# A change to a kernel

A Trainium2 kernel in Tile for eight cores. Each change is traced through the code before it is run; then its result is given, and at the end why.

## The inputs

From the reference program:

~~~python
D_MODEL = 2048
BATCH = 1
SEQ = 512
DEPTH = 1
HG_HEADS = 8
HG_HEAD_DIM = 128
HG_WIDTH = HG_HEADS * HG_HEAD_DIM
ML_HEADS = 4
ML_QK_DIM = 128
ML_V_DIM = 256
ML_QK_WIDTH = ML_HEADS * ML_QK_DIM
ML_V_WIDTH = ML_HEADS * ML_V_DIM
ML_CONV = 4
CHUNK = 64
D_FF = 5632
FFN_CONV = 3
EPS = 1e-6
SPLIT_SIZES = (HG_WIDTH, HG_WIDTH, HG_WIDTH, HG_WIDTH, 2 * ML_QK_WIDTH, ML_V_WIDTH, ML_V_WIDTH, ML_HEADS, ML_HEADS, D_MODEL, D_MODEL)
IN_WIDTH = sum(SPLIT_SIZES)
FG_OFFSET = sum(SPLIT_SIZES[:8])
kernel_name = "hybrid_hgrn2_mlstm_convffn_block"
_drawn_inputs = setup_float32
def setup_float32(seed: int = 0) -> dict:
    key = jax.random.key(0)
    ks = jax.random.split(key, 24)
    f32 = jnp.float32
    def nrm(k, shape, scale):
        return jax.random.normal(k, shape, f32) * scale
    def gains(k, shape):
        return 1.0 + nrm(k, shape, 0.05)
    b_in = nrm(ks[6], (DEPTH, IN_WIDTH), 0.02)
    b_in = b_in.at[:, FG_OFFSET:FG_OFFSET + ML_HEADS].add(jnp.linspace(3.0, 6.0, ML_HEADS, dtype=f32))
    return {
        "x": nrm(ks[0], (BATCH, SEQ, D_MODEL), 1.0),
        "norm_mix_pre": gains(ks[1], (DEPTH, D_MODEL)),
        "norm_mix_post": gains(ks[2], (DEPTH, D_MODEL)),
        "norm_ffn_pre": gains(ks[3], (DEPTH, D_MODEL)),
        "norm_ffn_post": gains(ks[4], (DEPTH, D_MODEL)),
        "w_in": nrm(ks[5], (DEPTH, D_MODEL, IN_WIDTH), D_MODEL ** -0.5),
        "b_in": b_in,
        "hg_lb_logits": nrm(ks[7], (DEPTH + 1, HG_WIDTH), 0.1),
        "hg_norm": gains(ks[8], (DEPTH, HG_WIDTH)),
        "ml_conv_w": nrm(ks[9], (DEPTH, ML_CONV, 2 * ML_QK_WIDTH), ML_CONV ** -0.5),
        "ml_conv_b": nrm(ks[10], (DEPTH, 2 * ML_QK_WIDTH), 0.02),
        "ml_norm": gains(ks[11], (DEPTH, ML_V_WIDTH)),
        "w_up_a": nrm(ks[12], (DEPTH, HG_WIDTH, D_MODEL), HG_WIDTH ** -0.5),
        "w_up_b": nrm(ks[13], (DEPTH, ML_V_WIDTH, D_MODEL), ML_V_WIDTH ** -0.5),
        "w_out": nrm(ks[14], (DEPTH, D_MODEL, D_MODEL), D_MODEL ** -0.5),
        "ffn_w_gate": nrm(ks[15], (DEPTH, D_MODEL, D_FF), D_MODEL ** -0.5),
        "ffn_w_up": nrm(ks[16], (DEPTH, D_MODEL, D_FF), D_MODEL ** -0.5),
        "ffn_conv_w": nrm(ks[17], (DEPTH, FFN_CONV, D_FF), FFN_CONV ** -0.5),
        "ffn_conv_b": nrm(ks[18], (DEPTH, D_FF), 0.02),
        "ffn_w_down": nrm(ks[19], (DEPTH, D_FF, D_MODEL), D_FF ** -0.5),
    }
def setup_float32(seed=0):
    import zlib
    import numpy as np
    out = dict(_drawn_inputs(seed))
    spreads = {}
    factors = {'hg_lb_logits': 6.629, 'ml_conv_b': 6.63, 'ffn_conv_b': 4.901}
    for name, (base, spread) in spreads.items():
        noise = np.random.default_rng([zlib.crc32(name.encode()), seed]).standard_normal(out[name].shape)
        drawn = base * np.exp(spread * noise) if base else spread * noise
        out[name] = __import__('jax').numpy.asarray(drawn.astype(out[name].dtype))
    for name, factor in factors.items():
        out[name] = (out[name] * factor).astype(out[name].dtype)
    return out
def setup_inputs():
    return {k: jnp.asarray(v).astype(jnp.bfloat16) for k, v in setup_float32(0).items()}
~~~

## The kernel

This version passes the check below. Parts that the changes do not touch are left out, as marked.

~~~python
import numpy as np
from concourse import bass, mybir
BF = mybir.dt.bfloat16
F32 = mybir.dt.float32
ALU = mybir.AluOpType
ACT = mybir.ActivationFunctionType
AX = mybir.AxisListType
ALL = ("core_a", "core_b", "hbm")
EPS = 1e-6
D = 2048
T = 512
H = 256
K1 = 1024
def input_shard_spec():
    return {
        "norm_mix_post": (None, ALL),
        "norm_ffn_pre": (None, ALL),
        "norm_ffn_post": (None, ALL),
        "hg_lb_logits": (None, ALL),
        "hg_norm": (None, ALL),
        "ml_norm": (None, ALL),
        "w_up_a": (None, None, ALL),
# ... lines 23 to 30 left out
def _tables():
    i = np.arange(128)
    le = (i[:, None] <= i[None, :])
    maskbig = np.where(le, 0.0, 1e4)
    hgmask = (le & (i[:, None] // 64 == i[None, :] // 64)).astype(np.float64)
    sel = np.zeros((8, 16))
    for r in range(8):
        sel[r, 0:8] = (np.arange(8) // 2 == r // 2)
        sel[r, 8:12] = (np.arange(4) == r // 2)
        sel[r, 12:16] = (np.arange(4) == r // 2)
    big = np.concatenate([le.astype(np.float64), maskbig, hgmask], axis=1)
    return np.eye(128, dtype=np.float32), big.astype(np.float32), sel.astype(np.float32)
def kernel(tc, ins, outs):
    nc = tc.nc
    V, S, PE, G, SP = nc.vector, nc.scalar, nc.tensor, nc.gpsimd, nc.sync
# ... lines 46 to 53 left out
    GROUPS = [list(range(8))]
    with (
        tc.sbuf_pool(name="P", bufs=1) as P,
        tc.sbuf_pool(name="C", bufs=1) as C,
        tc.psum_pool(name="ps", bufs=4) as PS,
        tc.manual_schedule(),
    ):
        def at(off_k, shape, dt, name):
            return P.tile(shape, dt, name=name, offset=int(off_k * K1))
        def region(lo, hi):
            pos = [lo * K1]
            def alloc(shape, dt, name):
                n = int(np.prod(shape[1:])) * (4 if dt == F32 else 2)
                t = P.tile(shape, dt, name=name, offset=int(pos[0]))
                pos[0] += -(-n // 32) * 32
                assert pos[0] <= hi * K1, name
                return t
            return alloc
# ... lines 72 to 98 left out
        RX = region(0, 16)
        RU = region(176, 190.6)
        RV = region(36.5, 40)
        ident_f = C.tile([128, 128], F32, name="ident_f")
        big = C.tile([128, 384], F32, name="big")
        tri, maskbig = big[:, 0:128], big[:, 128:256]
        ident = C.tile([128, 128], BF, name="ident")
        ones_bf = C.tile([128, 128], BF, name="ones_bf")
        hgmask = C.tile([128, 128], mybir.dt.uint16, name="hgmask")
        ones_f = C.tile([128, 128], F32, name="ones_f")
        mhalf = C.tile([128, 8], F32, name="mhalf")
        epsc = C.tile([128, 1], F32, name="epsc")
        sel = C.tile([128, 16], F32, name="sel")
        prow1 = C.tile([38, 128], BF, name="prow1")
        prowf = at(172, [4, 704], BF, "prowf")
        pf = C.tile([128, 80], F32, name="pf")
        bivb = C.tile([128, 520], BF, name="bivb")
        g3b = C.tile([128, 256], BF, name="g3b")
        ld = lambda dst, src: SP.dma_start(out=dst, in_=src)
        XS = 1280
# ... lines 119 to 128 left out
        def big_ld(dst, src, depth=2):
            i = SP.dma_start(out=dst, in_=src)
            for o in paced[-depth:][:1] * (len(paced) >= depth) + hold:
                tc.add_manual_dep(i.ins, o.ins.name,
                                  mybir.DependencyInfo(mybir.DependencyClass.Sync, mybir.DependencyReason.DATA))
            hold.clear()
            paced.append(i)
# ... lines 136 to 179 left out
        def rsq(dst, src, n, scale):
            V.tensor_scalar(dst, src, scale, EPS, ALU.mult, ALU.add)
            G.tensor_tensor(out=dst, in0=dst, in1=mhalf[:, 0:n], op=ALU.pow)
        nsem = [0]
        def send(cc, dst, src):
            sem = cc.sems[nsem[0]]
            nsem[0] += 1
            inc = cc.remote_dma_broadcast_einops(dst, src, remote_sem=sem, repeat="R p f -> S p R f")
            cc.wait_inc(sem, inc, acquire=[dst])
        hsl = [slice(0, H), slice(H, T)]
        ssr = [C.tile([128, 8, 2], F32, name=f"ssr{i}") for i in range(2)]
        strec = [C.tile([128, 8, 6], F32, name=f"strec{i}") for i in range(2)]
        rxr = C.tile([64, 8, 2], F32, name="rxr")
        rbx = at(151, [128, T], BF, "rbx")
        def tok(p, n0=0, n1=T):
            V.tensor_tensor(p, p, rbx[:, n0:n1], ALU.mult)
        hqb = C.tile([128, 1], F32, name="hqb")
        rxs = C.tile([128, 4, 2], F32, name="rxs")
        sga = C.tile([128, 2, T], BF, name="sga")
        sgb = C.tile([128, 2, T], BF, name="sgb")
        xoT = C.tile([128, 2, T], BF, name="xoT")
        uu = [u_a, None]
        W1 = region(0, 16)
        def mm16(p, W, c0, n0, n1, k0=0, k1=16):
            for k in range(k0, k1):
                if n1 - n0 == T:
                    PE.matmul(p[:].rearrange("p (h t) -> p h t", h=2), W[:, k, c0:c0 + 128], hT[:, :, k, :],
                              start=(k == 0), stop=(k == 15))
                else:
                    PE.matmul(p[:], W[:, k, c0:c0 + 128], hT[:, n0 // H, k, :], start=(k == 0), stop=(k == 15))
        def h_tok(j, k):
            return hT[:, j // 2, k, (j % 2) * 128:(j % 2) * 128 + 128]
        def proj(W, c0, n0, n1, tag="mm"):
            p = PS.tile([128, n1 - n0], F32, name="pp", tag=tag)
            mm16(p, W, c0, n0, n1)
            return p
        def gate_half(W, dst, col, hh, blocks):
            for b in blocks:
                p = proj(W, b * 128, hh * H, (hh + 1) * H)
                tok(p[:], hh * H, hh * H + H)
                S.activation(dst[:, b, hsl[hh]], p[:], ACT.Sigmoid, bias=pf[:, col + b:col + b + 1])
        qab = {}
        def up_part(hh, b):
            sl = hsl[hh]
            qa = PS.tile([128, H], F32, name="qa", tag="mm")
            for r in range(8):
                PE.matmul(qa[:], Wua[:, r, b * 128:(b + 1) * 128], yrec[:, r, 0, sl], start=(r == 0), stop=(r == 7))
            qb = PS.tile([128, H], F32, name="qb", tag="mm")
            for r in range(8):
                PE.matmul(qb[:], Wub[:, r, b * 128:(b + 1) * 128], yrec[:, r, 1, sl], start=(r == 0), stop=(r == 7))
            qab[hh, b] = qa, qb
        def up_merge(cc, hh, b):
            sl = hsl[hh]
            qa, qb = qab[hh, b]
            i = 2 * hh + b
            V.tensor_tensor(m1[b][:], qa[:], sga[:, b, sl], ALU.mult)
            V.tensor_tensor(m2[b][:], qb[:], sgb[:, b, sl], ALU.mult)
            V.tensor_tensor(mg[i][:], m1[b][:], m2[b][:], ALU.add)
            send(cc, mrec[:, :, b, sl], mg[i][:])
        def wout_half(cc, hh, blocks=(0, 1)):
            sl = hsl[hh]
            for b in blocks:
                p = PS.tile([128, H], F32, name="pmo", tag="mm")
# ... lines 243 to 251 left out
        def wout_stats(cc, hh):
            pst = PS.tile([128, 6], F32, name="pst", tag="ra", bufs=2)
            for jj in range(2):
                for s in (0, 2, 1):
                    for b in range(2):
                        PE.matmul(pst[:, jj * 3 + s:jj * 3 + s + 1], sqs[b][:, s, jj * 128:(jj + 1) * 128],
                                  ones_bf[:, 0:1], start=(b == 0), stop=(b == 1))
            V.tensor_copy(stt[hh][:], pst[:])
            send(cc, strec[hh][:], stt[hh][:])
        def stats(hh):
            h2 = slice(2 * hh, 2 * hh + 2)
            V.tensor_reduce(st6[:], strec[hh][:].rearrange("p r s -> p s r"), AX.X, ALU.add)
            s3 = st6[:].rearrange("p (j s) -> p j s", s=3)
            rsq(r1[:, h2], s3[:, :, 0], 2, 1.0 / D)
            diags(r1, dg1, hh)
            bcast(dg1, r1b, hh)
            V.tensor_tensor(t2[:], s3[:, :, 2], r1[:, h2], ALU.mult)
            V.scalar_tensor_tensor(t2[:], s3[:, :, 1], 2.0, t2[:], ALU.mult, ALU.add)
            V.tensor_tensor(t2[:], t2[:], r1[:, h2], ALU.mult)
            V.tensor_tensor(t2[:], t2[:], rxs[:, h2, 1], ALU.add)
            rsq(r2[:, h2], t2[:], 2, 1.0 / D)
        def diags(rc, dg, hh):
            for jj in range(2):
                c = rc[:, 2 * hh + jj:2 * hh + jj + 1]
                V.tensor_scalar(dg[jj][:], ident_f[:], c, None, ALU.mult)
                if len(dg) == 4:
                    V.scalar_tensor_tensor(dg[2 + jj][:], ident_f[:], c, dg[jj][:], ALU.mult, ALU.subtract)
        def bcast(dg, rb, hh):
            pb = PS.tile([128, 2, 128], F32, name="pb", tag="ra", bufs=2)
            n = len(dg)
            for jj in range(2):
                for i in range(jj, n, 2):
                    PE.matmul(pb[:, jj, :], ones_bf[:], dg[i][:], start=(i == jj), stop=(i >= n - 2))
            S.copy(rb[:, hsl[hh]], pb[:].rearrange("p j t -> p (j t)"))
        def make_u(cc, hh):
            sl = hsl[hh]
            for b in range(2):
                V.tensor_tensor(x2T[:, b, sl], mo1[:, b, sl], r1b[:, sl], ALU.mult)
                V.tensor_tensor(x2T[:, b, sl], x2T[:, b, sl], xoT[:, b, sl], ALU.add)
                uop.append(V.tensor_scalar(us[hh][:, b, :], x2T[:, b, sl], pf[:, 36 + b:37 + b], None, ALU.mult))
                send(cc, uu[hh][:, :, b, :], us[hh][:, b, :])
# ... lines 293 to 296 left out
        ) as cc:
            warm = PS.tile([128, 128], F32, name="warm", tag="ro", bufs=2)
            def keep_warm(n):
                for _ in range(n):
                    PE.matmul(warm[:], ones_bf[:], ones_bf[:], start=True, stop=True)
            ssp = C.tile([64, 2], F32, name="ssp")
            sspd = C.tile([64, 2], F32, name="sspd")
            rx2 = C.tile([64, 2], F32, name="rx2")
            dgx = at(174, [64, 8, 64], BF, "dgx")
            dg1 = [C.tile([128, 128], BF, name=f"dg1{j}") for j in range(2)]
            def xnorm():
                S.activation(junk[0:64, 0:1152], xow[:, 0:1152], ACT.Square, accum_out=ssp[:, 0:1])
                V.scalar_tensor_tensor(junk[0:64, 1152:], xow[:, 1152:], 1.0, xow[:, 1152:], ALU.mult, ALU.mult,
                                       accum_out=ssp[:, 1:2])
                V.tensor_scalar(sspd[:], ssp[:], 1.0 / D, EPS, ALU.mult, ALU.add, accum_out=rx2[:, 0:1])
                V.tensor_tensor(rx2[:, 1:2], ssp[:, 0:1], ssp[:, 1:2], ALU.add)
                G.tensor_tensor(out=rx2[:, 0:1], in0=rx2[:, 0:1], in1=mhalf[0:64, 0:1], op=ALU.pow)
                send(cc, rxr[:], rx2[:])
            def xev(dst, src, k, eng):
                if eng == "a":
                    S.activation(dst, src, ACT.Copy, scale=pf[:, k:k + 1])
                else:
                    V.tensor_scalar(dst, src, pf[:, k:k + 1], None, ALU.mult)
            def xtr0(k):
                pt = PS.tile([128, H], BF, name="pt", tag=("ra", "ro")[k % 2], bufs=2)
                for j in range(2):
                    PE.transpose(pt[:, j * 128:(j + 1) * 128], xt[j][:, k * 128:(k + 1) * 128], ident[:])
                xev(hT[:, 0, k, :], pt[:], k, "va"[k % 2])
            def xtr1(j, i):
                pt = PS.tile([128, 2, 128], BF, name="pt", tag=("ra", "ro")[i % 2], bufs=2)
                for c in range(2):
                    k = 2 * i + c
                    PE.transpose(pt[:, c, :], xt[j][:, k * 128:(k + 1) * 128], ident[:])
                for c in range(2):
                    xev(h_tok(j, 2 * i + c), pt[:, c, :], 2 * i + c, "avavavav"[i])
            def xrb():
                G.tensor_tensor(out=dgx[:], in0=ident[0:64, 0:64].rearrange("p (o t) -> p o t", o=1).broadcast_to([64, 8, 64]),
                                in1=rxr[:, :, 0:1].broadcast_to([64, 8, 64]), op=ALU.mult)
                for c in range(2):
                    G.tensor_copy(rxs[64 * c:64 * c + 64], rxr[:].rearrange("p (j c) s -> p j c s", c=2)[:, :, c, :])
            def xrb_mm():
                pb = PS.tile([128, T], F32, name="pb", tag="ra", bufs=2)
                PE.matmul(pb[:], ones_bf[0:64, :], dgx[:].rearrange("p r t -> p (r t)"), start=True, stop=True)
                S.copy(rbx[:], pb[:])
            keep_warm(30)
            pfp = PS.tile([128, 72], BF, name="pfp", tag="ro", bufs=2)
            PE.transpose(pfp[:, 0:16], prow1[0:16, :], ident[0:16, 0:16])
            V.tensor_copy(pf[:, 0:16], pfp[:, 0:16])
            keep_warm(6)
            pga = [PS.tile([128, H], F32, name="pga", tag="mm") for _ in range(2)]
            LAG = 8
# ... lines 348 to 358 left out
            pqk = PS.tile([128, T], F32, name="pqk", tag="mm")
# ... lines 360 to 373 left out
            pfp2 = PS.tile([128, 72], BF, name="pfp2", tag="ro", bufs=2)
            PE.transpose(pfp2[:, 0:38], prow1[:], ident[0:38, 0:38])
            V.tensor_copy(pf[:, 16:38], pfp2[:, 16:38])
            lbc = C.tile([128, 3], F32, name="lbc")
            dl = C.tile([128, 1], F32, name="dl")
# ... lines 379 to 409 left out
            g8 = C.tile([128, 4, 8], F32, name="g8")
            gt = C.tile([128, 4, 2], F32, name="gt")
# ... lines 412 to 418 left out
            def i_mm(j):
                pi.append(PS.tile([128, 128], F32, name="pi", tag="mm"))
                for k in range(16):
                    PE.matmul(pi[j][:], h_tok(j, k), Wiv[:, k, 0:128], start=(k == 0), stop=(k == 15))
            def v_mm(j, k0=0, k1=16):
                if k0 == 0:
                    pv[j] = PS.tile([128, 136], F32, name="pv", tag="mm")
                for k in range(k0, k1):
                    PE.matmul(pv[j][:], h_tok(j, k), Wiv[:, k, 128:264], start=(k == 0), stop=(k == 15))
            def tok_evac(dst, p, j, c0, c1):
                V.scalar_tensor_tensor(dst, p, rxs[:, j, 0:1], bivb[:, c0:c1], ALU.mult, ALU.add)
            def i_evac(j):
                tok_evac(iv[:, j, 0:128], pi[j][:], j, 0, 128)
            def v_evac(j):
                tok_evac(iv[:, j, 128:256], pv[j][:, 0:128], j, 128, 256)
            def g8_evac(j):
                tok_evac(g8[:, j, :], pv[j][:, 128:136], j, 256, 264)
            p = proj(Wf, 0, 0, T)
            tok(p[:])
            V.tensor_tensor(qk1[:], acq[:], sgc[:], ALU.mult)
            send(cc, qkrec[:], qk1[:])
            S.activation(sgf[:], p[:], ACT.Sigmoid, bias=pf[:, 17:18])
            kk_op = V.tensor_scalar(kk[:], sgf[:], lbc[:, 2:3], lbc[:, 1:2], ALU.mult, ALU.add)
            hold.append(kk_op)
            big_ld(Wog[:, :, 128:256], win[:, :, bass.ds(pid * 128 + 3072, 128)])
            ld(xo[:], x_d.rearrange("(j p) d -> p j d", p=128)[:, :, bass.ds(pid * 256, 256)])
            ld(g3b[:], ins["norm_ffn_post"][0:1, :].broadcast_to([128, 256]))
            SP.dma_start(out=qkT[:], in_=qkrec[:, bass.ds(head * 2, 2), :])
            big_ld(Wgb[:], win[:, :, bass.ds(pid * 256 + 9224, 256)])
            big_ld(Wua[:], kview("w_up_a", 0, 256))
            big_ld(Wub[:], kview("w_up_b", 0, 256))
            S.activation(sgf[:], sgf[:], ACT.Ln, scale=lbc[:, 1:2], bias=lbc[:, 0:1])
            i_mm(0)
            pff = PS.tile([128, 24], BF, name="pff", tag="ro", bufs=2)
            for i in range(6):
                w = 128 if i < 5 else 64
                PE.transpose(pff[0:w, 4 * i:4 * i + 4], prowf[:, i * 128:i * 128 + w], ident[0:4, 0:4])
            i_evac(0)
            V.tensor_copy(pf[:, 40:60], pff[:, 0:20])
            V.tensor_copy(pf[0:64, 60:64], pff[0:64, 20:24])
            for j in range(1, 4):
                i_mm(j)
                i_evac(j)
                if j == 1:
                    V.tensor_tensor_scan(bcum[:], reset[:], sgf[:], 0.0, ALU.mult, ALU.add)
                    S.activation(expn[:], bcum[:], ACT.Exp, scale=-1.0)
                    S.activation(expb[:], bcum[:], ACT.Exp)
            for j in range(2):
                v_mm(j)
                g8_evac(j)
                v_evac(j)
                if j == 0:
                    V.tensor_tensor(ki[:], kk[:], expn[:], ALU.mult)
                    V.tensor_tensor(ke[:], ki[:].rearrange("p (n c) -> p n c", c=64),
                                    ebv[:, :, 63:64].broadcast_to([128, 8, 64]), ALU.mult)
            V.tensor_copy(hgmask[:], big[:, 256:384])
            g1 = C.tile([128, 4], F32, name="g1")
            lnw = C.tile([128, 1], F32, name="lnw")
            ebase = C.tile([128, 4], F32, name="ebase")
            V.memset(ebase[:], float(np.e))
            S.activation(lnw[:], ones_f[:, 0:1], ACT.Ln)
            v_mm(2)
            g8_evac(2)
            v_evac(2)
            Wout = at(152, [128, 16, 256], BF, "Wout")
            for c in range(0, 16, 4):
                big_ld(Wout[:, c:c + 4, :], kview("w_out", 0, 256)[:, c:c + 4, :])
            v_mm(3, 0, 7)
            pk = PS.tile([128, 4, 128], BF, name="pk", tag="ro", bufs=2)
            for i in range(4):
                PE.transpose(pk[:, i, :], kef[:, i * 128:(i + 1) * 128], ident[:])
            S.copy(kz[0:64, :, 0, :], pk[0:64])
            S.copy(kz[64:128, :, 1, :], pk[64:128])
            v_mm(3, 7, 16)
            g8_evac(3)
            lf = C.tile([128, 4], F32, name="lf")
            lfc = C.tile([128, 5], F32, name="lfc")
            V.memset(lfc[:, 0:1], 0.0)
            Bc = C.tile([128, 4], F32, name="Bc")
            ac = C.tile([128, 4], F32, name="ac")
            em = C.tile([128, 4], F32, name="em")
            lnc = C.tile([128, 1], F32, name="lnc")
            V.memset(lnc[:], 0.5 * float(np.log(128.0)))
            V.tensor_tensor(g8[:], g8[:], sel[:, 8:16].rearrange("p (o h) -> p o h", o=1).broadcast_to([128, 4, 8]),
                            ALU.mult)
            V.tensor_reduce(gt[:], g8[:].rearrange("p j (g h) -> p j g h", h=4), AX.X, ALU.add)
            igv, fgv = gt[:, :, 0], gt[:, :, 1]
            V.scalar_tensor_tensor(g1[:], fgv, -1.0, fgv, ALU.mult, ALU.min)
            G.tensor_tensor(out=g1[:], in0=ebase[:], in1=g1[:], op=ALU.pow)
            S.activation(g1[:], g1[:], ACT.Ln, bias=ones_f[:, 0:1])
            v_evac(3)
            pq = PS.tile([128, T], F32, name="pq", tag="mm")
            mm16(pq, Wq, 0, 0, T, 0, 4)
            pkv = [PS.tile([128, 4, 128], F32, name=f"pkv{i}", tag=("ro", "ra")[i], bufs=2) for i in range(2)]
            def kv_mm(n):
                PE.matmul(pkv[n // 4][:, n % 4, :], kz[:, n // 2, n % 2, :], iv[:, n // 2, 0:128], start=True, stop=True)
            Sb = RU([128, 7, 128], BF, "Sb")
            Sf = RU([128, 2, 128], F32, "Sf")
            def state(n):
                p = pkv[n // 4][:, n % 4, :]
                if n == 0:
                    V.tensor_copy(Sf[:, 1, :], p)
                else:
                    V.scalar_tensor_tensor(Sf[:, (n + 1) % 2, :], Sf[:, n % 2, :], ebv[:, n, 63:64], p,
                                           ALU.mult, ALU.add)
                G.tensor_copy(Sb[:, n, :], Sf[:, (n + 1) % 2, :])
            pog = []
            og_at = [0, 0]
            def og(n):
                for _ in range(n):
                    j, k = og_at
                    if j == 4:
                        return
                    if k == 0:
                        pog.append(PS.tile([128, 256], F32, name="pog", tag="mm"))
                    PE.matmul(pog[j][:], h_tok(j, k), Wog[:, k, :], start=(k == 0), stop=(k == 15))
                    og_at[1] += 1
                    if og_at[1] == 16:
                        og_at[0], og_at[1] = j + 1, 0
            ogs = RU([128, 4, 256], BF, "ogs")
            th = P.tile([128, 4, 256], BF, name="th", offset=1056)
            def og_evac(j):
                tok_evac(ogs[:, j, :], pog[j][:], j, 264, 520)
                S.activation(th[:, j, :], ogs[:, j, :], ACT.Tanh, scale=0.5)
            for n in range(7):
                kv_mm(n)
            mm16(pq, Wq, 0, 0, T, 4, 8)
            state(0)
            state(1)
            V.scalar_tensor_tensor(lf[:], fgv, 0.0, g1[:], ALU.min, ALU.subtract)
            V.tensor_tensor_scan(lfc[:, 1:5], ones_f[:, 0:4], lf[:], 0.0, ALU.mult, ALU.add)
            pB = PS.tile([128, 4], F32, name="pB", tag="ro", bufs=2)
            PE.matmul(pB[:], tri, lf[:], start=True, stop=False)
            PE.matmul(pB[:], ones_f[:], lfc[:, 0:4], start=False, stop=True)
            for n in range(2, 4):
                state(n)
            V.tensor_tensor(ac[:], igv, pB[:], ALU.subtract)
            V.tensor_copy(Bc[:], pB[:])
            for n in range(4, 7):
                state(n)
            mm16(pq, Wq, 0, 0, T, 8, 12)
            pa = PS.tile([128, T], F32, name="pa", tag="ra", bufs=2)
            for j in range(4):
                PE.matmul(pa[:, j * 128:(j + 1) * 128], ac[:, j:j + 1].broadcast_to([128, 128]), ident_f[:],
                          start=True, stop=True)
            V.tensor_tensor_scan(Mbc[:], ones_f[:, 0:1].broadcast_to([128, T]), pa[:], 0.0, ALU.mult, ALU.max)
            mm16(pq, Wq, 0, 0, T, 12, 16)
            Wfg = at(16, [128, 16, 640], BF, "Wfg")
            def wf_ld(W, n, e):
                for c in range(0, 16, 4):
                    big_ld(W[:, c:c + 4, e], kview(n, 0, 640)[:, c:c + 4, e])
            wfg2 = lambda: wf_ld(Wfg, "ffn_w_gate", slice(256, 640))
            wf_ld(Wfu, "ffn_w_up", slice(0, 256))
            wf_ld(Wfg, "ffn_w_gate", slice(0, 256))
            wf_ld(Wfu, "ffn_w_up", slice(256, 640))
            tok(pq[:])
            S.activation(thq[:], pq[:], ACT.Tanh, scale=0.5, bias=hqb[:])
            og(4)
            psT = PS.tile([128, 4, 128], F32, name="psT", tag="ro", bufs=2)
            for j in range(4):
                sl = slice(j * 128, (j + 1) * 128)
                PE.matmul(psT[:, j, :], kT[:, sl], qT[:, sl], start=True, stop=True)
            pk2 = PS.tile([128, 3, 128], BF, name="pk2", tag="ro", bufs=2)
            for j in range(3):
                PE.transpose(pk2[:, j, :], kT[:, j * 128:(j + 1) * 128], ident[:])
            ss4 = C.tile([128, 4], F32, name="ss4")
            jk = RX([128, 128], BF, "jk")
            po = {}
            def hg_out(hh):
                po[hh] = p = PS.tile([128, 2, 128], F32, name="po", tag="ra", bufs=2)
                for jj in range(2):
                    j = 2 * hh + jj
                    PE.matmul(p[:, jj, :], at_sb[:, j, :], iv[:, j, 0:128], start=True, stop=False)
                    if j:
                        PE.matmul(p[:, jj, :], qz[:, j, 0, :], Sb[:, 2 * j - 1, :], start=False, stop=False)
                    PE.matmul(p[:, jj, :], qz[:, j, 1, :], Sb[:, 2 * j, :], start=False, stop=True)
                for jj in range(2):
                    S.activation(jk[:], p[:, jj, :], ACT.Square, accum_out=ss4[:, 2 * hh + jj:2 * hh + jj + 1])
            Db = RU([128, 4, 128], BF, "Db")
            gb = RV([128, 3, 128], BF, "gb")
            qp = RV([128, 3, 128], BF, "qp")
            Pm = RU([128, 4, 128], BF, "Pm")
            kt2 = RV([128, 3, 128], BF, "kt2")
            Cf = RU([128, 2, 129], F32, "Cf")
            Cb = RV([128, 3, 129], BF, "Cb")
            e5 = C.tile([128, 5], F32, name="e5")
            Mend = Mbc[:].rearrange("p (j t) -> p j t", t=128)[:, :, 127]
            def dts(hh):
                for j in (2 * hh, 2 * hh + 1):
                    Mj = Mbc[:, j * 128:(j + 1) * 128]
                    V.scalar_tensor_tensor(Dt[:, j, :], Mj, ac[:, j:j + 1], maskbig, ALU.subtract, ALU.max)
                S.activation(Db[:, 2 * hh:2 * hh + 2, :], Dt[:, 2 * hh:2 * hh + 2, :], ACT.Exp, scale=-1.0)
            def pms(hh):
                h2 = slice(2 * hh, 2 * hh + 2)
                V.tensor_tensor(Pm[:, h2, :], psT[:, h2, :], Db[:, h2, :], ALU.mult)
            def gbe(j):
                S.activation(gb[:, j, :], Mbc[:, 128 * j + 128:128 * j + 256], ACT.Exp, scale=-1.0,
                             bias=Mbc[:, 128 * j + 127:128 * j + 128])
            V.tensor_tensor(e5[:, 0:3], ac[:, 0:3], Mend[:, 0:3], ALU.subtract)
            V.tensor_tensor(e5[:, 3:5], Mend[:, 0:2], Mend[:, 1:3], ALU.subtract)
            S.activation(e5[:], e5[:], ACT.Exp)
            dts(0)
            for j in range(3):
                S.activation(kt2[:, j, :], pk2[:, j, :], ACT.Copy, scale=e5[:, j:j + 1])
            gbe(0)
            qe = RX([128, T], BF, "qe")
            V.scalar_tensor_tensor(qe[:], pq[:], pf[:, 16:17], expb[:], ALU.add, ALU.mult)
            pms(0)
            V.tensor_tensor(qp[:, 0, :], qT[:, 128:256], gb[:, 0, :], ALU.mult)
            for c in range(2):
                q4 = lambda t: t[:].rearrange("p (j c t) -> p j c t", c=2, t=64)[:, :, c, :]
                V.scalar_tensor_tensor(qz[:, :, c, 64 * c:64 * c + 64], q4(thq), 1.0, q4(qe), ALU.add, ALU.mult)
            og(8)
            pc = PS.tile([128, 3, 129], F32, name="pc", tag="mm")
            pM = PS.tile([128, 4], F32, name="pM", tag="ro", bufs=2)
            for j in range(4):
                PE.matmul(pM[:, j:j + 1], Mbc[:, j * 128:(j + 1) * 128], ident_f[:, 0:1], start=True, stop=True)
            for j in range(3):
                PE.matmul(pc[:, j, :], kt2[:, j, :], iv[:, j, 128:257], start=True, stop=True)
            V.tensor_copy(Cf[:, 1, :], pc[:, 0, :])
            G.tensor_copy(Cb[:, 0, :], Cf[:, 1, :])
            V.tensor_tensor(em[:], pM[:], Bc[:], ALU.add)
            S.activation(em[:], em[:], ACT.Exp, scale=-1.0, bias=lnc[:])
            dts(1)
            pat = PS.tile([128, 4, 128], F32, name="pat", tag="ra", bufs=2)
            for i in range(4):
                for c in range(2):
                    PE.matmul(pat[:, i, 64 * c:64 * c + 64], ki[:, i * 128:(i + 1) * 128],
                              qz[:, i, c, 64 * c:64 * c + 64], start=True, stop=True)
            gbe(1)
            gbe(2)
            for j in range(1, 3):
                V.scalar_tensor_tensor(Cf[:, (j + 1) % 2, :], Cf[:, j % 2, :], e5[:, 2 + j:3 + j], pc[:, j, :],
                                       ALU.mult, ALU.add)
                G.tensor_copy(Cb[:, j, :], Cf[:, (j + 1) % 2, :])
            SQ = 0.5 * 128.0 ** -0.5
            ssl = C.tile([128, 4], F32, name="ssl")
            den = C.tile([128, 4], F32, name="den")
            rden = C.tile([128, 4], F32, name="rden")
            sst = C.tile([128, 8, 2], F32, name="sst")
            ssum = C.tile([128, 2], F32, name="ssum")
            rdb = C.tile([128, 4], F32, name="rdb")
            rda = C.tile([128, 4], F32, name="rda")
            ybt = P.tile([128, 4, 128], BF, name="ybt", offset=3104)
            yg = RX([128, 4, 128], BF, "yg")
            ya = P.tile([128, T], BF, name="ya", offset=4128)
            yb = RX([128, T], BF, "yb")
            dga = [P.tile([128, 128], BF, name=f"dga{j}", offset=int(K1 * (168 + j / 4))) for j in range(4)]
            dgb = [P.tile([128, 128], BF, name=f"dgb{j}", offset=int(K1 * (169 + j / 4))) for j in range(4)]
            pns = {}
            def ml_mm(hh):
                pns[hh] = pn = PS.tile([128, 2, 129], F32, name="pn", tag="mm")
                for j in (2 * hh, 2 * hh + 1):
                    jj = j - 2 * hh
                    PE.matmul(pn[:, jj, :], Pm[:, j, :], iv[:, j, 128:257], start=True, stop=(j == 0))
                    if j:
                        PE.matmul(pn[:, jj, :], qp[:, j - 1, :], Cb[:, j - 1, :], start=False, stop=True)
            def ml_out(hh):
                pn = pns[hh]
                h2 = slice(2 * hh, 2 * hh + 2)
                V.scalar_tensor_tensor(den[:, h2], pn[:, :, 128], -1.0, em[:, h2], ALU.mult, ALU.max)
                V.tensor_tensor(den[:, h2], den[:, h2], pn[:, :, 128], ALU.max)
                V.reciprocal(rden[:, h2], den[:, h2])
                for j in (2 * hh, 2 * hh + 1):
                    V.tensor_scalar(hn[:, j, :], pn[:, j - 2 * hh, 0:128], rden[:, j:j + 1], None, ALU.mult)
                    S.activation(jk[:], hn[:, j, :], ACT.Square, accum_out=ssl[:, j:j + 1])
                send(cc, ssr[hh][:], ssl[:, h2])
            def hg_norm(hh):
                h2 = slice(2 * hh, 2 * hh + 2)
                rsq(rda[:, h2], ss4[:, h2], 2, SQ * SQ / 128)
                V.scalar_tensor_tensor(ogs[:, h2, 128:256], th[:, h2, 128:256], 1.0, ogs[:, h2, 128:256], ALU.add, ALU.mult)
                V.tensor_tensor(yg[:, h2, :], po[hh][:], ogs[:, h2, 128:256], ALU.mult)
                for j in (2 * hh, 2 * hh + 1):
                    V.tensor_scalar(dga[j][:], ident[:], rda[:, j:j + 1], None, ALU.mult)
            def ml_norm(hh):
                h2 = slice(2 * hh, 2 * hh + 2)
                V.scalar_tensor_tensor(ybt[:, h2, :], th[:, h2, 0:128], 1.0, hn[:, h2, :], ALU.add, ALU.mult)
                V.tensor_tensor(sst[:], ssr[hh][:], sel[:, 0:8].rearrange("p (r o) -> p r o", o=1).broadcast_to([128, 8, 2]),
                                ALU.mult)
                V.tensor_reduce(ssum[:], sst[:].rearrange("p r s -> p s r"), AX.X, ALU.add)
                rsq(rdb[:, h2], ssum[:], 2, 1.0 / 256)
            def ml_diag(hh):
                for j in (2 * hh, 2 * hh + 1):
                    V.tensor_scalar(dgb[j][:], ident[:], rdb[:, j:j + 1], None, ALU.mult)
            def y_send(hh, which):
                src, dg, dst, gain, sc = ((yg, dga, ya, 32, 0.5 * SQ), (ybt, dgb, yb, 33, 0.5))[which]
                py = PS.tile([128, H], F32, name="py", tag="ro", bufs=2)
                for jj in range(2):
                    PE.matmul(py[:, jj * 128:(jj + 1) * 128], src[:, 2 * hh + jj, :], dg[2 * hh + jj][:], start=True, stop=True)
                V.tensor_scalar(dst[:, hsl[hh]], py[:], pf[:, gain:gain + 1], sc, ALU.mult, ALU.mult)
                send(cc, yrec[:, :, which, hsl[hh]], dst[:, hsl[hh]])
            og(8)
            ml_mm(0)
            ml_out(0)
            pms(1)
            V.copy_predicated(at_sb[:], hgmask[:].rearrange("p (o t) -> p o t", o=1).broadcast_to([128, 4, 128]), pat[:])
            for j in range(1, 3):
                V.tensor_tensor(qp[:, j, :], qT[:, 128 * j + 128:128 * j + 256], gb[:, j, :], ALU.mult)
            og_evac(0)
            og(12)
            og_evac(1)
            og(8)
            hg_out(0)
            hg_norm(0)
            ml_mm(1)
            og(8)
            hg_out(1)
            pgb = [PS.tile([128, H], F32, name="pgb", tag="mm") for _ in range(2)]
            mm16(pgb[0], Wgb, 0, 0, H, 0, 8)
            ml_norm(0)
            y_send(0, 0)
            ml_diag(0)
            mm16(pgb[0], Wgb, 0, 0, H, 8, 16)
            mm16(pgb[1], Wgb, 128, 0, H, 0, 8)
            y_send(0, 1)
            og_evac(2)
            ml_out(1)
            mm16(pgb[1], Wgb, 128, 0, H, 8, 16)
            for b in range(2):
                tok(pgb[b][:], 0, H)
                S.activation(sgb[:, b, 0:H], pgb[b][:], ACT.Sigmoid, bias=pf[:, 24 + b:25 + b])
            og(16)
            og_evac(3)
            mo1 = W1([128, 2, T], BF, "mo1")
            us = [W1([128, 2, H], BF, f"us{i}") for i in range(2)]
            x2T = W1([128, 2, T], BF, "x2T")
            m1 = [W1([128, H], BF, f"m1{i}") for i in range(2)]
            m2 = [W1([128, H], BF, f"m2{i}") for i in range(2)]
            mg = [W1([128, H], BF, f"mg{i}") for i in range(4)]
            sqs = [W1([128, 3, H], BF, f"sqs{i}") for i in range(2)]
            x2s = W1([128, 4, 256], BF, "x2s")
            stt = [C.tile([128, 6], F32, name=f"stt{i}") for i in range(2)]
            r1 = C.tile([128, 4], F32, name="r1")
            r2 = C.tile([128, 4], F32, name="r2")
            t2 = C.tile([128, 2], F32, name="t2")
            st6 = C.tile([128, 6], F32, name="st6")
            r1b = at(15, [128, T], BF, "r1b")
            dg2 = [at(151 + i / 4, [128, 128], BF, f"dg2{i}") for i in range(4)]
            up_part(0, 0)
            up_merge(cc, 0, 0)
            up_part(0, 1)
            up_merge(cc, 0, 1)
            hg_norm(1)
            ml_norm(1)
            gate_half(Wga, sga, 22, 1, (0,))
            y_send(1, 0)
            ml_diag(1)
            pg1 = PS.tile([128, H], F32, name="pp", tag="mm")
            mm16(pg1, Wga, 128, H, T, 0, 8)
            for b in range(2):
                px = PS.tile([128, T], BF, name="px", tag="ra", bufs=2)
                for j in range(4):
                    PE.transpose(px[:, j * 128:(j + 1) * 128], xo[:, j, b * 128:(b + 1) * 128], ident[:])
                V.tensor_copy(xoT[:, b, :], px[:])
            wout_half(cc, 0, (0,))
            y_send(1, 1)
            wout_half(cc, 0, (1,))
            mm16(pg1, Wga, 128, H, T, 8, 16)
            tok(pg1[:], H, T)
            S.activation(sga[:, 1, H:], pg1[:], ACT.Sigmoid, bias=pf[:, 23:24])
            pgb = [PS.tile([128, H], F32, name="pgb", tag="mm") for _ in range(2)]
            mm16(pgb[0], Wgb, 0, H, T, 0, 4)
            wout_stats(cc, 0)
            mm16(pgb[0], Wgb, 0, H, T, 4, 16)
            mm16(pgb[1], Wgb, 128, H, T)
            tok(pgb[0][:], H, T)
            S.activation(sgb[:, 0, H:], pgb[0][:], ACT.Sigmoid, bias=pf[:, 24:25])
            stats(0)
            up_part(1, 0)
            make_u(cc, 0)
            tok(pgb[1][:], H, T)
            S.activation(sgb[:, 1, H:], pgb[1][:], ACT.Sigmoid, bias=pf[:, 25:26])
            hold.append(uop[0])
            wfg2()
            Wtl = at(36, [128, 16, 128], BF, "Wtl")
            for c in range(0, 16, 8):
                big_ld(Wtl[:, c:c + 8, 0:64], kview("ffn_w_gate", 640, 704)[:, c:c + 8, :])
                big_ld(Wtl[:, c:c + 8, 64:128], kview("ffn_w_up", 640, 704)[:, c:c + 8, :])
            up_merge(cc, 1, 0)
            diags(r2, dg2, 0)
            up_part(1, 1)
            up_merge(cc, 1, 1)
        arec = at(40, [128, 8, 6, T], BF, "arec")
        x2r = at(176, [128, 8, 4, 256], BF, "x2r")
        uu[1] = at(168, [128, 8, 2, H], BF, "u_b")
        Wd = at(111, [128, 8, 5, 256], BF, "Wd")
        Wdt = at(131, [128, 4, 256], BF, "Wdt")
        wd = ins["ffn_w_down"][0].rearrange("(r f) e -> f r e", f=704)
        for i in range(5):
            for r in range(0, 8, 4):
                big_ld(Wd[:, r:r + 4, i, :], wd[i * 128:(i + 1) * 128, r:r + 4, :])
        for par in range(2):
            big_ld(Wdt[64 - 64 * par:128 - 64 * par, :, :],
                   wd[640:704].rearrange("p (m two) e -> p m two e", two=2)[:, :, par, :])
        W2 = region(6, 10)
        r2b = W2([128, T], F32, "r2b")
        fact = [W2([128, H], BF, f"fact{i}") for i in range(4)]
        W5 = region(133, 135)
        ge = [W5([128, H], BF, f"ge{i}") for i in range(2)]
        um = [W5([128, H], BF, f"um{i}") for i in range(2)]
        W6 = region(108.5, 111)
        acc = [W6([128, H], F32, f"facc{i}") for i in range(2)]
        nblk = [0]
        gp = [C.tile([128, 2 + H], BF, name=f"gp{i}") for i in range(2)]
        halo = C.tile([128, 6, 2], BF, name="halo")
        def ffn_mm(W, c0, hh, p=None, i0=0, i1=16):
            p = p or PS.tile([128, H], F32, name="pf", tag="mm")
            for i in range(i0, i1):
                b, r = i // 8, i % 8
                PE.matmul(p[:], W[:, 2 * r + b, c0:c0 + 128], uu[hh][:, r, b, :], start=(i == 0), stop=(i == 15))
            return p
        def ffn_evac(cc, i, hh, pg, pu):
            n = nblk[0]
            nblk[0] += 1
            hs = hsl[hh]
            a, g, u, f = acc[n % 2], ge[n % 2], um[n % 2], fact[n % 4]
            q = gp[n % 2]
            P_ = slice(0, 128 if i < 5 else 64)
            O_ = P_ if i < 5 else slice(64, 128)
            wc = lambda j: pf[P_, 40 + 4 * i + j:41 + 4 * i + j]
            G.tensor_copy(q[P_, 0:2], halo[P_, i, :])
            V.tensor_tensor(q[P_, 2:], pg[P_, :], r2b[P_, hs], ALU.mult)
            if hh == 0:
                G.tensor_copy(halo[P_, i, :], q[P_, H:])
            V.tensor_scalar(a[P_, :], q[P_, 2:], wc(2), None, ALU.mult)
            for j in (1, 0):
                V.scalar_tensor_tensor(a[P_, :], q[P_, j:j + H], wc(j), a[P_, :], ALU.mult, ALU.add)
            S.activation(g[O_, :], a[P_, :], ACT.Gelu_apprx_tanh, bias=wc(3))
            V.tensor_tensor(u[O_, :], pu[O_, :], r2b[O_, hs], ALU.mult)
            V.tensor_tensor(f[O_, :], u[O_, :], g[O_, :], ALU.mult)
            send(cc, arec[O_, :, i, hs], f[O_, :])
        def ffn_block(cc, i, hh):
            if i < 5:
                pg = ffn_mm(Wfg, i * 128, hh)
                pu = ffn_mm(Wfu, i * 128, hh)
            else:
                pg = pu = ffn_mm(Wtl, 0, hh)
            ffn_evac(cc, i, hh, pg, pu)
        def tails(hh):
            for m in range(4):
                S.copy(arec[0:64, 2 * m, 5, hsl[hh]], arec[64:128, 2 * m + 1, 5, hsl[hh]])
        nsem[0] = 0
        with tc.collective(replica_groups=GROUPS, shared_outs=[uu[1][:], strec[1][:], arec[:], x2r[:]], sems=16) as cc:
            G.memset(halo[:], 0.0)
            pg0 = ffn_mm(Wfg, 0, 0, None, 0, 8)
            pu0 = ffn_mm(Wfu, 0, 0, None, 0, 8)
            ffn_mm(Wfg, 0, 0, pg0, 8, 16)
            bcast(dg2, r2b, 0)
            ffn_mm(Wfu, 0, 0, pu0, 8, 16)
            ffn_evac(cc, 0, 0, pg0, pu0)
            pg1 = ffn_mm(Wfg, 128, 0, None, 0, 8)
            wout_half(cc, 1, (0,))
            ffn_mm(Wfg, 128, 0, pg1, 8, 16)
            wout_half(cc, 1, (1,))
            pu1 = ffn_mm(Wfu, 128, 0, None, 0, 12)
            wout_stats(cc, 1)
            ffn_mm(Wfu, 128, 0, pu1, 12, 16)
            ffn_evac(cc, 1, 0, pg1, pu1)
            pg2 = ffn_mm(Wfg, 256, 0)
            pu2 = ffn_mm(Wfu, 256, 0)
            stats(1)
            make_u(cc, 1)
            diags(r2, dg2, 1)
            ffn_evac(cc, 2, 0, pg2, pu2)
            for i in range(3, 6):
                ffn_block(cc, i, 0)
                if i == 3:
                    bcast(dg2, r2b, 1)
            for b in range(2):
                px = PS.tile([128, 4, 128], BF, name="px2", tag="ra", bufs=2)
                for j in range(4):
                    PE.transpose(px[:, j, :], x2T[:, b, j * 128:(j + 1) * 128], ident[:])
                V.tensor_copy(x2s[:, :, b * 128:(b + 1) * 128], px[:])
            send(cc, x2r[:].rearrange("p r j e -> p r (j e)"), x2s[:].rearrange("p j e -> p (j e)"))
            for i in range(6):
                ffn_block(cc, i, 1)
                if i == 1:
                    tails(0)
            tails(1)
        frec = [at(135 + 4.0625 * j, [128, 8, 130], F32, f"frec{j}") for j in range(4)]
        fst = C.tile([128, 8, 2], F32, name="fst")
        nsem[0] = 0
        with tc.collective(replica_groups=GROUPS, shared_outs=[t[:] for t in frec] + [fst[:]], sems=6) as cc:
            W3 = region(152, 160)
            ffs = [W3([128, 130], F32, f"ffs{j}") for j in range(4)]
            jk3 = W3([128, 256], BF, "jk3")
            W7 = region(4, 13)
            ot = [W7([128, D], BF, f"ot{i}") for i in range(2)]
            s3 = C.tile([128, 16], F32, name="s3")
            r3 = C.tile([128, 4], F32, name="r3")
            def down(j):
                sl = slice(j * 128, (j + 1) * 128)
                w = 256 if j < 3 else 128
                for h in range(256 // w):
                    e = slice(h * w, h * w + w)
                    p = PS.tile([128, w], F32, name="pd", tag="mm")
                    for i in range(5):
                        for r in range(8):
                            PE.matmul(p[:], arec[:, r, i, sl], Wd[:, r, i, e], start=(i == 0 and r == 0), stop=False)
                    for m in range(4):
                        PE.matmul(p[:], arec[:, 2 * m, 5, sl], Wdt[:, m, e], start=False, stop=(m == 3))
                    S.activation(jk3[:, 0:w], p[:], ACT.Square, accum_out=ffs[j][:, 128 + h:129 + h])
                    if h:
                        send(cc, fst[:], ffs[j][:, 128:130])
                    c = slice(h * w // 2, (h + 1) * w // 2)
                    V.tensor_tensor(ffs[j][:, c].bitcast(BF), p[:], g3b[:, e], ALU.mult)
# ... lines 925 to 927 left out
            def final_r(j):
                st = frec[j][:, :, 128:129] if j < 3 else fst[:]
                ns = 1 if j < 3 else 2
                r = r3[:, j:j + 1]
                V.tensor_scalar(s3[:, 0:8 * ns].rearrange("p (r o) -> p r o", o=ns), st, 1.0 / D, EPS,
                                ALU.mult, ALU.add, accum_out=r)
                G.tensor_tensor(out=r, in0=r, in1=mhalf[:, 0:1], op=ALU.pow)
# ... lines 935 to 967 left out
~~~

## The check

Each version is built for the chip and then run in the instruction-level simulator with its race detector on. The run must end, and the outputs must be finite and agree with the reference within bounds. A version can fail by a data race, a semaphore race, a deadlock, NaN or inf, wrong values, a read of memory that it has not written, or a refusal by the build. The simulator fills memory that was never written with NaN and refuses most reads of bytes that still belong to an earlier tile. Tile gives a tile its slot at its first write; tiles of one tag take their slots in the order in which the code first writes them, while other ready work may be reordered; a deadlock over slots is found when the kernel is built.

## Change 1, to the kernel above

~~~diff
--- before.py
+++ after.py
@@ -628,7 +628,9 @@
             for c in range(2):
                 q4 = lambda t: t[:].rearrange("p (j c t) -> p j c t", c=2, t=64)[:, :, c, :]
                 V.scalar_tensor_tensor(qz[:, :, c, 64 * c:64 * c + 64], q4(thq), 1.0, q4(qe), ALU.add, ALU.mult)
-            og(8)
+            og(12)
+            warm = PS.tile([128, 128], F32, name="warm", tag="ra", bufs=2)
+            keep_warm(7)
             pc = PS.tile([128, 3, 129], F32, name="pc", tag="mm")
             pM = PS.tile([128, 4], F32, name="pM", tag="ro", bufs=2)
             for j in range(4):
@@ -721,7 +723,7 @@
             hg_out(0)
             hg_norm(0)
             ml_mm(1)
-            og(8)
+            og(4)
             hg_out(1)
             pgb = [PS.tile([128, H], F32, name="pgb", tag="mm") for _ in range(2)]
             mm16(pgb[0], Wgb, 0, 0, H, 0, 8)
~~~

### Trace

1. Hunk one: `og(8)` before `pc` becomes `og(12)`. It touches the `mm` banks of `pog`, and reads `hT` and `Wog`. A new `warm` PSUM tile, [128,128] F32, goes on tag `ra` (bufs=2), and `keep_warm(7)` follows. Hunk two: the `og(8)` after `ml_mm(1)` becomes `og(4)`.

2. Does `keep_warm` write the old `warm` or the new one? Its body is `PE.matmul(warm[:], ones_bf[:], ones_bf[:], start=True, stop=True)`, and both `warm` assignments stand in `kernel` itself. Python looks a closure variable up at call time, so the seven matmuls write the new tile. The old `ro` tile is not revived.

3. Are those matmuls legal? `ones_bf` is [128,128] bf16 and the earlier `keep_warm(30)` already read it, so its writer comes before. The output has 128 fp32 columns, 512 bytes, inside one 2 KiB bank. The Trainium skill's PSUM page says that `first_mm` clears bits over the whole bank for the quadrants written. Two live tiles never share a bank, so no open group loses its bits. Seven writes to one place by one engine complete in program order, as the TensorE page states for MATMULs.

4. PSUM space: `mm` takes 4 banks, `ra` 2 and `ro` 2, eight in all. The new tile uses an existing tag, so no bank is added.

5. The `ra` sequence, with slots A and B. Before: `pkv[1]` A, `pa` B, `pat` A, `po[0]` B, `po[1]` A. After: `pkv[1]` A, `pa` B, `warm` A, `pat` B, `po[0]` A, `po[1]` B, `px` A, `px` B.
 - `warm` needs `pkv[1]` free. Its readers are `state(4)` to `state(6)`, all written earlier.
 - `pat` needs `pa` free. Its reader is the `Mbc` scan, also earlier.
 - `po[0]` needs only the seven matmuls finished, since nothing reads `warm`.
 - `po[1]` needs `pat` free through `V.copy_predicated(at_sb[:]...`, which stands before `hg_out(0)`.
 - The first `px` needs `po[0]`, read by the Square activations and `hg_norm(0)`. The second needs `po[1]`, read last in `hg_norm(1)`. Both come before `px`.
 Every holder is released by work that is earlier in the code.

6. Do the `og` counts still cover four tiles of 16? Before: 4+8+8+12+8+8+16=64. After: 4+12+8+12+8+4+16=64. By trips:
 - `og(4)`: j0, k0-3.
 - `og(12)`: j0, k4-15; `pog[0]` is complete.
 - `og(8)`: j1, k0-7.
 - `og(12)`: j1, k8-15, then j2, k0-3.
 - `og(8)`: j2, k4-11.
 - `og(4)`: j2, k12-15.
 - `og(16)`: j3.
 The `stop` at k=15 falls once per tile.

7. Is each evacuation after its group is complete? `og_evac(0)` follows the first `og(8)`, and j0 is complete. `og_evac(1)` follows the later `og(12)`, and j1 is complete. `og_evac(2)` comes after `og(4)`, at cumulative 48, the old figure there. `og_evac(3)` follows `og(16)`.

8. `pog[2]` is now first written inside the second `og(12)`, before `og_evac(1)`. Can its `mm` slot deadlock? The order is `pq`, `pog[0]`, `pc`, `pog[1]`, `pn0`, `pog[2]`, `pn1`, `pgb`, `pgb`, `pog[3]`, the same as before. `pn0` takes the bank of `pq`, whose last reader is the `qe` instruction. `pog[2]` takes that of `pc`, freed by VectorE's reads in the `Cf` instructions, which are written before this `og(12)`. VectorE reaches the read in `og_evac(0)`, which frees `pog[0]`, after `ml_out(0)`, `pms(1)` and `copy_predicated`, which need `pn0`, `psT` and `pat`, all issued earlier on TensorE. No wait points forward. `pn1` takes the bank of `pn0`, read in `ml_out(0)` before. The first `pgb` needs `pog[0]`, released by `og_evac(0)`, also earlier.

9. Does j1's evacuation collide with j2's matmuls? The tiles hold different banks, so VectorE reading `pog[1]` while TensorE writes `pog[2]` is no bank conflict.

10. Moved reads: cumulative progress is never below the old one, so no read of `Wog` or `hT` moves later, into memory that another tile takes over. Earlier reads need their loads written in the code before. The loads of `Wog` 0:128 are left out, but between the grown call and the next `og` no printed line loads `Wog`, so the loads that the old calls read were traced before.

11. The left-out parts of `wout_half` and the final section cannot be checked for `keep_warm`. The old tile had to leave `ro` for `psT` and `pk2` to be live together, so a late call, which would keep its slot held, would already have deadlocked. No `send`, collective semaphore or paced load moves.

12. Weighing: the riskiest new access is the early first write of `pog[2]`, closed by `og_evac(0)` standing before that `og(12)`. The extra `ra` tile has no reader and frees itself. The forecast is a pass.

Verdict before the run: it passes the check (chance of passing: 94 in 100).

### Result

The version passed the check.

## Why change 1 passed

A near version deadlocked:

~~~text
concourse.bass_interp.DeadlockException: Deadlock detected!
Tile pgb_1019 (needed by I-1049, InstMatmult from kernel.py::209) is waiting for a slot of tag 'mm' of pool 'ps' (bufs=4); all of that tag's slots are held by pgb_1018, pn_995, pog_1004, pog_966.
If the tiles on a line above must be live at the same time, raise bufs= for their tag or give some of them another tag.
Core 0, ins I-1050, InstMatmult from kernel.py::209 deadlocked waiting for instruction I-1049, InstMatmult from kernel.py::209 to start in instruction I-1050
Core 0, ins I-1051, InstMatmult from kernel.py::209 deadlocked waiting for instruction I-1050, InstMatmult from kernel.py::209 to start in instruction I-1051
[cut]
~~~

From that version to this one:

~~~diff
--- before.py
+++ after.py
@@ -724,5 +724,5 @@
             hg_norm(0)
             ml_mm(1)
-            og(8)
+            og(4)
             hg_out(1)
             pgb = [PS.tile([128, H], F32, name="pgb", tag="mm") for _ in range(2)]
~~~

The tightest place is `pgb = [PS.tile([128, H], F32, name="pgb", tag="mm") for _ in range(2)]`. Tag `mm` has four slots, and there `pog[2]` and the second `pn` are still held: `og_evac(2)` and `ml_out(1)` read them later. The two `pgb` tiles need the other two slots. The last reads of `pq`, `pc`, `pog[0]`, `pog[1]` and the first `pn` all stand earlier in the code, so no other tile holds those.

The `og` calls up to there add up to 4+12+8+12+8+4 = 48, exactly three tiles of 16. So `pog[3]` is first written only in `og(16)`, after `pgb` is read.

The near version has `og(8)`: 52 matmuls, so the last four write `pog[3]`, and with both `pgb` five tiles claim the four slots. Its message lists the holders: `pgb_1018`, `pn_995`, `pog_1004`, `pog_966`, which the code identifies as the first `pgb`, the second `pn`, `pog[3]` and `pog[2]`. The second `pgb` waits.

The likely cycle is this. In code order its first eight matmuls precede those of `y_send(0, 1)` on TensorE. VectorE's read of that `py` precedes `og_evac(2)` and `ml_out(1)`, and the reads that would free the other two holders come later still. The code, the slot rule of the check and the message decide the count of slots; the message as cut does not print the rest of the cycle. The new `ra` tile has no reader and is freed after its seven matmuls.

On a chip. No chip run of this version is shown, and a pass in the simulator leaves that open.

The trace in hindsight. The deciding facts are in steps 6 to 8: `og(4)` ends j2 at 48, and `pog[3]` comes after both `pgb`. Step 8 checks only "The first `pgb`" and never reaches the second, where the near version stopped; so the tight count was listed, not tested.

Step 10's "were traced before" is an inference: no step traces the `Wog` loads. Some are left out, so that step leaned on the printed lines between the two calls; the pass settles it for the simulator.

Step 12 names the early `pog[2]` as riskiest, closed by `og_evac(0)`. `pc` was also released by then, by the `Cf` updates, so that line alone does not close it. Which bank each tile takes, as steps 5 and 8 state, is not printed.

The other sums recount correctly.

To carry over. When matmuls of a multi-tile accumulation move between calls, recount where each tile is first written, and at each later allocation of that tag count the live tiles against `bufs`, including the last tile of a pair.
